# A change to a kernel

A Trainium2 kernel in Tile. Each change is traced through the code before it is run; then its result is given, and at the end why.

## The inputs

From the reference program:

~~~python
D_MODEL = 1024
BATCH = 1
SEQ = 1024
DEPTH = 2
CHUNK = 64
EPS = 1e-6
D_CONV = D_MODEL // 2
N_CONV_GROUPS = 4
CONV_WIDTH = 31
D_POOL = D_MODEL // 2
POOL_WINDOWS = (2, 4, 8, 16)
N_POOL_GROUPS = len(POOL_WINDOWS)
POOL_GROUP = D_POOL // N_POOL_GROUPS
HG_HEADS = 8
HG_DK = D_MODEL // HG_HEADS
HG_DV = HG_DK
D_HG = HG_HEADS * HG_DK
D_FF = -(-8 * D_MODEL // (3 * 256)) * 256
N_EVEN = (DEPTH + 1) // 2
N_ODD = DEPTH // 2
kernel_name = "hybrid_conformer_pool_hgrn2_trunk"
_drawn_inputs = setup_inputs
def setup_inputs(seed: int = 0) -> dict:
    key = jax.random.key(seed)
    ks = jax.random.split(key, 20)
    nrm = lambda k, shape, s: jax.random.normal(k, shape, jnp.float32) * s
    gain = lambda k, shape: 1.0 + 0.05 * jax.random.normal(k, shape, jnp.float32)
    d_in0 = 2 * D_CONV + D_POOL
    return {
        "x": jax.random.normal(ks[0], (BATCH, SEQ, D_MODEL), jnp.float32),
        "norm_mix_g": gain(ks[1], (DEPTH, D_MODEL)),
        "norm_ffn_g": gain(ks[2], (DEPTH, D_MODEL)),
        "final_g": gain(ks[3], (D_MODEL,)),
        "cp_w_in": nrm(ks[4], (N_EVEN, D_MODEL, d_in0), D_MODEL ** -0.5),
        "cp_dw_w": nrm(ks[5], (N_EVEN, CONV_WIDTH, D_CONV), CONV_WIDTH ** -0.5),
        "cp_dw_b": nrm(ks[6], (N_EVEN, D_CONV), 0.01),
        "cp_ln_g": gain(ks[7], (N_EVEN, D_CONV)),
        "cp_ln_b": nrm(ks[8], (N_EVEN, D_CONV), 0.01),
        "cp_pool_w": nrm(ks[9], (N_EVEN, N_POOL_GROUPS, POOL_GROUP, POOL_GROUP), POOL_GROUP ** -0.5),
        "cp_pool_scale": gain(ks[10], (N_EVEN, D_POOL)),
        "cp_w_out": nrm(ks[11], (N_EVEN, D_CONV + D_POOL, D_MODEL), (D_CONV + D_POOL) ** -0.5),
        "hg_w_in": nrm(ks[12], (N_ODD, D_MODEL, 4 * D_HG), D_MODEL ** -0.5),
        "hg_lb_logits": nrm(ks[13], (DEPTH, D_HG), 0.1),
        "hg_gn_g": gain(ks[14], (N_ODD, D_HG)),
        "hg_w_out": nrm(ks[15], (N_ODD, D_HG, D_MODEL), D_HG ** -0.5),
        "ffn_w1": nrm(ks[16], (DEPTH, D_MODEL, D_FF), D_MODEL ** -0.5),
        "ffn_w3": nrm(ks[17], (DEPTH, D_MODEL, D_FF), D_MODEL ** -0.5),
        "ffn_w2": nrm(ks[18], (DEPTH, D_FF, D_MODEL), D_FF ** -0.5),
    }
def setup_inputs(seed=0):
    import zlib
    import numpy as np
    out = dict(_drawn_inputs(seed))
    spreads = {}
    factors = {'cp_dw_b': 4.37, 'cp_ln_b': 8.0, 'hg_gn_g': 2.713}
    for name, (base, spread) in spreads.items():
        noise = np.random.default_rng([zlib.crc32(name.encode()), seed]).standard_normal(out[name].shape)
        drawn = base * np.exp(spread * noise) if base else spread * noise
        out[name] = __import__('jax').numpy.asarray(drawn.astype(out[name].dtype))
    for name, factor in factors.items():
        out[name] = (out[name] * factor).astype(out[name].dtype)
    return out
~~~

## The kernel

This version passes the check below. Parts that the changes do not touch are left out, as marked.

~~~python
from contextlib import ExitStack, nullcontext
import numpy as np
import concourse.bass as bass
import concourse.tile as tile
from concourse import mybir
from concourse._compat import with_exitstack
F32 = mybir.dt.float32
F32R = mybir.dt.float32r
I32 = mybir.dt.int32
U8 = mybir.dt.uint8
AF = mybir.ActivationFunctionType
ALU = mybir.AluOpType
AX = mybir.AxisListType
P = 128
T = 1024
D = 1024
KT = D // P
H = 512
NH = T // H
DCONV = 512
CW = 31
NC4 = DCONV // P
PAD = 32
DFF = 2816
NJ = DFF // P
HEADS = 8
EPS = 1e-6
PH = 4
PG = P // PH
PT = T // PH
PS = (CW - 2 + PH) // PH + 1
RSQRT_MAGIC = float(0x5F3759DF)
R_MIX, R_FFN, R_DWB, R_LNG, R_LNB, R_PSC, R_GN, R_LB, R_FIN, R_END = 0, 16, 32, 36, 40, 44, 48, 56, 72, 80
@with_exitstack
def trunk(ctx: ExitStack, tc: tile.TileContext, a, out):
    nc = tc.nc
    PSUM = bass.MemoryType.PSUM
    const = ctx.enter_context(tc.tile_pool(name="const", bufs=1))
    hpool = ctx.enter_context(tc.tile_pool(name="hpool", bufs=1))
    actp = ctx.enter_context(tc.tile_pool(name="actp", bufs=1))
    psg = ctx.enter_context(tc.tile_pool(name="psg", bufs=4, space=PSUM))
    psm = ctx.enter_context(tc.tile_pool(name="psm", bufs=4, space=PSUM))
    nacc = ctx.enter_context(tc.tile_pool(name="nacc", bufs=3))
    wpool = ctx.enter_context(tc.tile_pool(name="wpool", bufs=1))
    NACT, NRAW, NSPLIT = 48, 2, 3
    HI = 1_000_000
    def gbank(name):
        return psg.tile([P, H], F32, tag="g", name=name)
    def mbank(name):
        return psm.tile([P, H], F32, tag="m", name=name)
    def act(name):
        return actp.tile([P, H], F32R, tag="act", name=name, bufs=NACT)
    def f32(t):
        return t.bitcast(F32)
    ident = const.tile([P, P], F32, name="ident")
    prow = actp.tile([P, H], F32, tag="act", name="prow", bufs=NACT)[:R_END, :P]
    dwrow = actp.tile([P, H], F32, tag="act", name="dwrow", bufs=NACT)[:CW * NC4, :P]
    masks = const.tile([P, 9, 64], U8, name="masks")
    with tc.high_priority(offset=2 * HI):
        nc.scalar.dma_start(out=ident, in_=a["c_ident"])
        nc.scalar.dma_start(out=prow, in_=a["params"])
        nc.scalar.dma_start(out=dwrow, in_=a["cp_dw_w"][0].rearrange("j (c p) -> (j c) p", p=P))
    ones = const.tile([P, P], F32, name="ones")
    nc.vector.memset(ones, 1.0)
    ones_r = const.tile([P, P], F32R, name="ones_r")
    nc.vector.tensor_copy(ones_r, ones)
    prm = const.tile([P, R_END], F32, name="prm")
    dww = const.tile([P, CW, NC4], F32, name="dww")
    lb = const.tile([P, HEADS], F32, name="lb")
    oml = const.tile([P, HEADS], F32, name="oml")
    def setup_params():
        pt = mbank("pt_prm")
        nc.tensor.transpose(pt[:, :R_END], prow, ident[:R_END, :R_END])
        nc.vector.tensor_copy(prm, pt[:, :R_END])
    def setup_taps():
        pw = mbank("pt_dww")
        nc.tensor.transpose(pw[:, :CW * NC4], dwrow, ident[:CW * NC4, :CW * NC4])
        nc.vector.tensor_copy(dww.rearrange("p j c -> p (j c)"), pw[:, :CW * NC4])
    def setup_lower_bounds():
        l0, l1 = prm[:, R_LB:R_LB + 8], prm[:, R_LB + 8:R_LB + 16]
        e = const.tile([P, 2, HEADS], F32, name="lb_e")
        m = const.tile([P, HEADS], F32, name="lb_m")
        nc.vector.tensor_tensor(m, l0, l1, ALU.max)
        nc.vector.tensor_tensor(e[:, 0], l0, m, ALU.subtract)
        nc.vector.tensor_tensor(e[:, 1], l1, m, ALU.subtract)
        nc.scalar.activation(e, e, AF.Exp)
        nc.vector.tensor_tensor(m, e[:, 0], e[:, 1], ALU.add)
        nc.vector.reciprocal(m, m)
        nc.vector.tensor_tensor(e[:, 0], e[:, 0], m, ALU.mult)
        nc.vector.tensor_tensor(e[:, 1], e[:, 1], m, ALU.mult)
        nc.vector.tensor_tensor(m, e[:, 0], e[:, 1], ALU.add)
        nc.vector.tensor_tensor(lb, m, e[:, 0], ALU.subtract)
        nc.vector.tensor_scalar(oml, lb, -1.0, 1.0, ALU.mult, ALU.add)
    small = ctx.enter_context(tc.tile_pool(name="small", bufs=4))
    def rsqrt(v, n, name):
        y = small.tile([P, 8], F32, tag="rs_y", name=f"y_{name}")[:, :n]
        t = small.tile([P, 8], F32, tag="rs_t", name=f"t_{name}")[:, :n]
        nc.vector.tensor_scalar(y.bitcast(I32), v.bitcast(I32), -0.5, RSQRT_MAGIC, ALU.mult, ALU.add)
        for _ in range(3):
            nc.vector.scalar_tensor_tensor(t, y, -0.5, y, ALU.mult, ALU.mult)
            nc.vector.tensor_tensor(t, t, v, ALU.mult)
            nc.vector.scalar_tensor_tensor(y, t, 1.5, y, ALU.add, ALU.mult)
        return y
    def mean_rsqrt(ss, n, count, name):
        v = small.tile([P, 8], F32, tag="rs_v", name=f"v_{name}")[:, :n]
        nc.vector.tensor_scalar(v, ss, 1.0 / count, EPS, ALU.mult, ALU.add)
        return rsqrt(v, n, name)
    uid = [0]
    def load(src, shape, leng=None):
        uid[0] += 1
        i, n = uid[0], shape[0] * shape[1]
        raw = wpool.tile([P, 1024], F32, tag="wraw", name=f"wr{i}", bufs=NRAW)[:, :n]
        wh = wpool.tile([P, 1024], F32R, tag="wh", name=f"wh{i}", bufs=NSPLIT)[:, :n]
        wl = wpool.tile([P, 1024], F32R, tag="wl", name=f"wl{i}", bufs=NSPLIT)[:, :n]
        nc.sync.dma_start(out=raw.rearrange("p (a b) -> p a b", a=shape[0]), in_=src)
        nc.scalar.copy(wh, raw)
        (leng or nc.vector).tensor_tensor(wl, raw, f32(wh), ALU.subtract)
        v = lambda t: t.rearrange("p (a b) -> p a b", a=shape[0])
        return v(wh), v(wl)
    def cols(w, m0, nm=1, k0=0, nk=None):
        nk = nk or w.shape[0] // P
        return w[k0 * P:(k0 + nk) * P, m0 * P:(m0 + nm) * P].rearrange("(a p) b -> p a b", p=P), (nk, nm * P)
    last_product = []
    def gemm_steps(ps, w, mo, xs, start=True, stop=True, ks=None):
        wh, wl = w
        ks = list(ks if ks is not None else range(len(xs)))
        for i, k in enumerate(ks):
            xh, xl = xs[k]
            lh, ll = wh[:, k, mo * P:(mo + 1) * P], wl[:, k, mo * P:(mo + 1) * P]
            with tc.issue_after(last_product[0]) if i == 0 and last_product else nullcontext():
                nc.tensor.matmul(ps, lh, xh, start=start and i == 0, stop=False)
            nc.tensor.matmul(ps, lh, xl, start=False, stop=False)
            mm = nc.tensor.matmul(ps, ll, xh, start=False, stop=stop and i == len(ks) - 1)
            yield
        last_product[:] = [mm.ins]
    def gemm(*args, **kw):
        for _ in gemm_steps(*args, **kw):
            pass
    def split(src, name, scale=None, leng=None):
        hi, lo = act(f"{name}h"), act(f"{name}l")
        if scale is None:
            nc.scalar.copy(hi, src)
            (leng or nc.vector).tensor_tensor(lo, src, f32(hi), ALU.subtract)
        else:
            nc.scalar.activation(hi, src, AF.Copy, scale=scale)
            nc.vector.scalar_tensor_tensor(lo, src, scale, f32(hi), ALU.mult, ALU.subtract)
        return hi, lo
    hT = [[hpool.tile([P, H], F32, tag=f"h{k}_{hf}", name=f"h{k}_{hf}") for hf in range(NH)] for k in range(KT)]
    def staged(name):
        return actp.tile([P, H], F32, tag="act", name=name, bufs=NACT)
    def temp(name):
        return nacc.tile([P, H], F32, tag="tmp", name=name)
    def broadcast(y, name, bank=mbank):
        yh = small.tile([P, 4], F32R, tag="bc_h", name=f"yh_{name}")
        yl = small.tile([P, 4], F32, tag="bc_l", name=f"yl_{name}")
        nc.vector.tensor_copy(yh, y)
        nc.vector.tensor_tensor(yl, y, f32(yh), ALU.subtract)
        bc = bank(f"bc_{name}")
        for i, v in enumerate((f32(yh), yl)):
            dg = temp(f"dg{i}_{name}").bitcast(F32R)
            nc.vector.tensor_tensor(dg.rearrange("p (t q) -> p t q", q=P), ident.unsqueeze(1).to_broadcast([P, 4, P]),
                                    v.unsqueeze(2).to_broadcast([P, 4, P]), ALU.mult)
            nc.tensor.matmul(bc, ones_r, dg, start=i == 0, stop=i == 1)
        return bc
    class Norm:
        def __init__(self, name, grow, last=False):
            self.name, self.grow, self.last = name, grow, last
            self.acc, self.n = [None] * NH, [0] * NH
            self.xs = [[None] * KT for _ in range(NH)]
        def gather(self, k, hf):
            g = prm[:, self.grow + k:self.grow + k + 1]
            if self.n[hf] == 0:
                self.acc[hf] = nacc.tile([P, H], F32, tag="nacc", name=f"nacc_{self.name}{hf}", bufs=2)
                nc.scalar.activation(self.acc[hf], hT[k][hf], AF.Square)
            else:
                sq = temp(f"sq_{self.name}{k}_{hf}")
                nc.scalar.activation(sq, hT[k][hf], AF.Square)
                (nc.vector if self.last else nc.gpsimd).tensor_tensor(self.acc[hf], self.acc[hf], sq, ALU.add)
            self.n[hf] += 1
            if self.last:
                nc.scalar.activation(hT[k][hf], hT[k][hf], AF.Copy, scale=g)
            else:
                self.xs[hf][k] = split(hT[k][hf], f"hn_{self.name}{k}_{hf}", scale=g)
        def rstd(self, hf):
            ps = mbank(f"ss_{self.name}{hf}")
            for t in range(4):
                nc.tensor.matmul(ps[:, t:t + 1], self.acc[hf][:, t * P:(t + 1) * P], ones[:, 0:1], start=True, stop=True)
            return mean_rsqrt(ps[:, :4], 4, D, f"{self.name}{hf}")
        def rows(self, hf, y):
            ps = broadcast(y, f"{self.name}{hf}")
            bc = nacc.tile([P, H], F32, tag="nacc", name=f"bcs_{self.name}{hf}", bufs=2)
            nc.scalar.copy(bc, ps)
            return bc
    def add_residual(k, hf, ps):
        nc.vector.tensor_tensor(hT[k][hf], hT[k][hf], ps, ALU.add)
    def layer0_mixer(norm_next):
        with tc.tile_pool(name="m0", bufs=2, reuse_waits="tile") as pool:
            xs = [[None] * KT for _ in range(NH)]
            rs, ys = [None] * NH, [None] * NH
            def load_x(hf):
                xt = []
                for t in range(4):
                    xt.append([staged(f"x{hf}_{t}_{i}") for i in range(2)])
                    for i in range(2):
                        nc.sync.dma_start(out=xt[t][i], in_=a["x"][0, hf * H + t * P:hf * H + (t + 1) * P, i * H:(i + 1) * H])
                return xt
            def squares(hf, xt):
                v = small.tile([P, 8], F32, tag="x_ss", name=f"x_ss{hf}", bufs=2)
                for t in range(4):
                    for i in range(2):
                        nc.scalar.activation(temp(f"xq{hf}_{t}_{i}"), xt[t][i], AF.Square,
                                             accum_out=v[:, 4 * i + t:4 * i + t + 1])
                return v
            def row_norms(hf, v):
                nc.vector.tensor_tensor(v[:, :4], v[:, :4], v[:, 4:], ALU.add)
                ys[hf] = mean_rsqrt(v[:, :4], 4, D, f"x{hf}")
                ps = broadcast(ys[hf], f"x{hf}")
                rs[hf] = nacc.tile([P, H], F32, tag="nacc", name=f"bcs_x{hf}", bufs=2)
                nc.scalar.copy(rs[hf], ps)
            def transpose_in(hf, xt, k, bank=mbank):
                ps = bank(f"xT{hf}_{k}")
                for t in range(4):
                    o = k % 4 * P
                    nc.tensor.transpose(ps[:, t * P:(t + 1) * P], xt[t][k // 4][:, o:o + P], ident)
                return ps
            def keep(hf, k, ps):
                xs[hf][k] = split(ps, f"hn0_{k}_{hf}", scale=prm[:, R_MIX + k:R_MIX + k + 1])
            def hold(hf, k, ps):
                if k % 2:
                    nc.vector.tensor_copy(hT[k][hf], ps)
                else:
                    nc.scalar.copy(hT[k][hf], ps)
            ats = [None] * NC4
            def glu_tile(c):
                if c < NC4 - 1:
                    at = pool.tile([P, PAD + T], F32, tag="a", name=f"a{c}", bufs=2)
                    nc.gpsimd.memset(at[:, :PAD], 0.0)
                else:
                    at = [staged(f"a{c}_{i}") for i in range(2)]
                ats[c] = at
                return at
            def glu(at, c, wv, wg, halves=range(NH)):
                pvs = []
                for hf in halves:
# ... lines 245 to 247 left out
                for hf, pv in zip(halves, pvs):
# ... lines 249 to 252 left out
                    nc.scalar.activation(sg, sg, AF.Sigmoid)
                    if c < NC4 - 1:
                        o = at[:, PAD + hf * H:PAD + (hf + 1) * H]
                        nc.vector.tensor_tensor(o, pv, rs[hf], ALU.mult)
                        nc.vector.tensor_tensor(o, o, sg, ALU.mult)
                        continue
                    v = temp(f"av{c}_{hf}s")
                    nc.vector.tensor_tensor(v, pv, rs[hf], ALU.mult)
                    v, sg = (x.rearrange("p (t r) -> p t r", r=PH) for x in (v, sg))
                    for i in range(2):
                        o = at[i].rearrange("p (r t) -> p t r", r=2)[:, hf * PT // 2:(hf + 1) * PT // 2, :]
                        nc.vector.tensor_tensor(o, v[:, :, 2 * i:2 * i + 2], sg[:, :, 2 * i:2 * i + 2], ALU.mult)
            w_in = a["cp_w_in"][0]
            w_out = a["cp_w_out"][0]
            with tc.high_priority(offset=2 * HI):
                x0 = load_x(0)
                setup_params()
                setup_taps()
                wv = load(*cols(w_in, 0), leng=nc.gpsimd)
                at = glu_tile(0)
                v0 = squares(0, x0)
                pend = [(0, k, transpose_in(0, x0, k, gbank if 3 < k < 7 else mbank)) for k in range(KT)]
                for p in pend:
                    keep(*p)
                wg = load(*cols(w_in, 4), leng=nc.gpsimd)
                x1 = load_x(1)
                for p in pend:
                    hold(*p)
                for k in range(KT):
                    ps = transpose_in(1, x1, k)
                    keep(1, k, ps)
# ... lines 284 to 293 left out
            band = pool.tile([P, 2, NC4, P], F32, name="band", bufs=1)
            nc.sync.dma_start(out=band, in_=a["c_band"].rearrange("p (b g t) -> p b g t", b=2, t=P))
            bprev = pool.tile([P, NC4, 16], F32, name="bprev", bufs=1)
            nc.sync.dma_start(out=bprev, in_=a["c_bprev"].rearrange("p (g t) -> p g t", t=16))
            yc = [pool.tile([P, T], F32, tag=f"y{c}", name=f"y{c}", bufs=1) for c in range(NC4)]
            ybuf = [[y[:, hf * H:(hf + 1) * H] for hf in range(NH)] for y in yc]
            def tap(at, j, t0, n):
                o = PAD - CW + 1 + j + t0
                return at[:, o:o + n]
            def conv(c, t0, n):
                acc, at = yc[c][:, t0:t0 + n], ats[c]
                for j in range(CW):
                    if j == 0:
                        nc.vector.tensor_scalar(acc, tap(at, j, t0, n), dww[:, j, c:c + 1],
                                                prm[:, R_DWB + c:R_DWB + c + 1], ALU.mult, ALU.add)
                    else:
                        nc.vector.scalar_tensor_tensor(acc, tap(at, j, t0, n), dww[:, j, c:c + 1], acc,
                                                       ALU.mult, ALU.add)
            traw = pool.tile([P, PH * PS * PH], F32, name="traw", bufs=1)
            nc.sync.dma_start(out=traw, in_=a["conv_taps"])
            taps = [pool.tile([P, PH * PS * PH], F32, name=f"taps{z}", bufs=1) for z in "hl"]
            nc.scalar.copy(taps[0].bitcast(F32R), traw)
            nc.vector.tensor_tensor(taps[1], traw, taps[0], ALU.subtract)
            diag = pool.tile([P, PG], F32, name="diag", bufs=1)
# ... lines 318 to 334 left out
            def conv_blocks(i, n):
                uid[0] += 1
                w = []
                for t, z in zip(taps, "hl"):
                    m = wpool.tile([P, 1024], F32R, tag=f"w{z}", name=f"cw{z}{i}", bufs=NSPLIT)[:, :n * P]
                    nc.gpsimd.tensor_tensor(
                        m.rearrange("p (a b) -> p a b", b=PG), diag.unsqueeze(1).to_broadcast([P, n * PH, PG]),
                        t[:, i * PH:(i + n) * PH].unsqueeze(2).to_broadcast([P, n * PH, PG]), ALU.mult)
                    w.append(m.rearrange("p (a b) -> p a b", b=P))
                return w
# ... lines 345 to 372 left out
            def project_a(c):
                with tc.high_priority(offset=HI):
                    wv, wg = load(*cols(w_in, c)), load(*cols(w_in, 4 + c))
                    glu(glu_tile(c), c, wv, wg)
# ... lines 377 to 381 left out
            with tc.high_priority(offset=HI):
# ... lines 383 to 385 left out
                def project_u(g, hf):
                    if hf == 0:
                        wu = load(*cols(w_in, 8 + g))
                        wp = pool.tile([P, P], F32, tag="wp", name=f"wp{g}", bufs=2)
                        nc.sync.dma_start(out=wp, in_=a["cp_pool_w"][0, g])
                        us["w"] = wu, wp
                    wu, wp = us["w"]
                    pu = gbank(f"u{g}_{hf}")
                    gemm(pu, wu, 0, xs[hf])
                    u = temp(f"u{g}_{hf}")
                    nc.scalar.copy(u, pu)
                    us[g, hf] = u, wp
                def map_u(g, hf):
                    u, wp = us[g, hf]
                    ps = mbank(f"uw{g}_{hf}")
                    for t in range(4):
                        nc.tensor.matmul(ps[:, t * P:(t + 1) * P], u[:, t * P:(t + 1) * P], wp, start=True, stop=True)
                    v = staged(f"v{g}_{hf}")
                    for t in range(4):
                        nc.scalar.activation(v[:, t * P:(t + 1) * P], ps[:, t * P:(t + 1) * P], AF.Copy,
                                             scale=ys[hf][:, t:t + 1])
                    vs[g, hf] = v
                def mean_u(g, hf):
                    v = vs[g, hf]
                    ps = mbank(f"um{g}_{hf}")
                    for t in range(4):
                        first = hf == 0 and t == 0
                        o = ps[:, t * P:(t + 1) * P]
                        nc.tensor.matmul(o, v[:, t * P:(t + 1) * P], band[:, 0 if first else 1, g], start=True, stop=first)
                        if not first:
                            pv = v[:, (t - 1) * P:t * P] if t else vs[g, 0][:, 3 * P:]
                            nc.tensor.matmul(o[:, :16], pv, bprev[:, g], start=False, stop=True)
                    ps_[hf][g] = split(ps, f"p{g}_{hf}", scale=prm[:, R_PSC + g:R_PSC + g + 1])
# ... lines 419 to 439 left out
            for hf in range(NH):
# ... lines 441 to 444 left out
                with tc.high_priority(offset=HI + HI // 2):
# ... lines 446 to 460 left out
                    bc = broadcast(y, f"ln{hf}")
                    for c in range(NC4):
                        t = temp(f"ly{hf}_{c}")
                        nc.vector.tensor_tensor(t, ybuf[c][hf], bc, ALU.mult)
                        nc.scalar.activation(t, t, AF.Silu, scale=prm[:, R_LNG + c:R_LNG + c + 1],
                                             bias=prm[:, R_LNB + c:R_LNB + c + 1])
                        as_[hf][c] = split(t, f"a{c}_{hf}")
            for hf in range(NH):
                for m2 in range(4):
                    wo = load(*cols(w_out, 2 * m2, 2, 0, 4))
                    for mo in range(2):
                        po = gbank(f"oa{m2}_{mo}_{hf}")
                        gemm(po, wo, mo, as_[hf])
                        add_residual(2 * m2 + mo, hf, po)
                        norm_next.gather(2 * m2 + mo, hf)
            setup_lower_bounds()
    BLOCKS = [2, 4, 4, 4, 4, 4]
    def ffn(layer, norm, norm_next, done=None):
        w1, w3, w2 = a["ffn_w1"][layer], a["ffn_w3"][layer], a["ffn_w2"][layer]
        nm = f"f{layer}"
        xs = norm.xs
        rs = [None] * NH
        j0 = 0
        for b, nb in enumerate(BLOCKS):
            hid = [[None] * nb for _ in range(NH)]
            for j in range(j0, j0 + nb):
                u1, u3 = load(*cols(w1, j)), load(*cols(w3, j))
                for hf in range(NH):
                    p1, p3 = gbank(f"{nm}p1_{j}_{hf}"), gbank(f"{nm}p3_{j}_{hf}")
                    gemm(p1, u1, 0, xs[hf])
                    if j == 0:
                        y = norm.rstd(hf)
                    gemm(p3, u3, 0, xs[hf])
                    if j == 0:
                        rs[hf] = norm.rows(hf, y)
                    s, u = temp(f"{nm}s{j}_{hf}"), temp(f"{nm}u{j}_{hf}")
                    nc.vector.tensor_tensor(s, p1, rs[hf], ALU.mult)
                    nc.scalar.activation(s, s, AF.Silu)
                    nc.vector.tensor_tensor(u, p3, rs[hf], ALU.mult)
                    nc.vector.tensor_tensor(s, s, u, ALU.mult)
                    hid[hf][j - j0] = split(s, f"{nm}g{j}_{hf}")
            last = b == len(BLOCKS) - 1
            per = 8 // nb
            def down(mg, hf, w):
                for mo in range(per):
                    po = gbank(f"{nm}o{b}_{mg}_{mo}_{hf}")
                    gemm(po, w, mo, hid[hf])
                    add_residual(mg + mo, hf, po)
                    if last:
                        norm_next.gather(mg + mo, hf)
            for halves in ([0], [1]) if last else (range(NH),):
                for mg in range(0, KT, per):
                    w = load(*cols(w2, mg, per, j0, nb))
                    for hf in halves:
                        down(mg, hf, w)
                if last and done is not None:
                    done(halves[0])
            j0 += nb
    def hgrn(pool, norm, norm_next):
        w_in, w_out = a["hg_w_in"][0], a["hg_w_out"][0]
        xs = norm.xs
        rs, ys = [None] * NH, [None] * NH
        state = [None] * HEADS
        def tl(tag, name, bufs):
            return pool.tile([P, H], F32, tag=tag, name=name, bufs=bufs)
        BEFORE = {0: 7, 2: 4, 4: 5, 6: 3, "k": 2, "S": 2, "o": 1, "T": 8}
        OUT_AT = {3: ([0, 1],), 7: ([2, 3], [4, 5])}
        def project(hd, tiles):
            F, Q, K, G, V = tiles
            pf = [None] * NH
            def forget(hf):
                if hd == 0:
                    rs[hf] = norm.rows(hf, ys[hf])
                f = tl("F", f"F{hd}_{hf}", 2)
                nc.vector.tensor_tensor(f, pf[hf], rs[hf], ALU.mult)
                nc.scalar.activation(f, f, AF.Sigmoid)
                nc.vector.tensor_scalar(f, f, oml[:, hd:hd + 1], lb[:, hd:hd + 1], ALU.mult, ALU.add)
                k = tl("K", f"K{hd}_{hf}", 2)
                nc.vector.tensor_scalar(k, f, -1.0, 1.0, ALU.mult, ALU.add)
                F[hf], K[hf] = f, k
            w = load(*cols(w_in, 8 + hd))
            for hf in range(NH):
                pf[hf] = gbank(f"pf{hd}_{hf}")
                yield from gemm_steps(pf[hf], w, 0, xs[hf])
                if hd == 0:
                    ys[hf] = norm.rstd(hf)
                    if hf:
                        forget(0)
                else:
                    forget(hf)
            w = load(*cols(w_in, hd))
            for hf in range(NH):
                ps = gbank(f"pq{hd}_{hf}")
                yield from gemm_steps(ps, w, 0, xs[hf])
                if hd == 0 and hf == 0:
                    forget(1)
                Q[hf] = tl("Q", f"Q{hd}_{hf}", 2)
                nc.vector.tensor_tensor(Q[hf], ps, rs[hf], ALU.mult)
            w = load(*cols(w_in, 16 + hd))
            for hf in range(NH):
                ps = gbank(f"pi{hd}_{hf}")
                yield from gemm_steps(ps, w, 0, xs[hf])
                vt = temp(f"VT{hd}_{hf}")
                nc.scalar.copy(vt, ps)
                pv = mbank(f"pV{hd}_{hf}")
                for c in range(4):
                    nc.tensor.transpose(pv[:, c * P:(c + 1) * P], vt[:, c * P:(c + 1) * P], ident)
                V[hf] = tl("V", f"V{hd}_{hf}", 3)
                for c in range(4):
                    nc.scalar.activation(V[hf][:, c * P:(c + 1) * P], pv[:, c * P:(c + 1) * P], AF.Copy,
                                         scale=ys[hf][:, c:c + 1])
            w = load(*cols(w_in, 24 + hd))
            for hf in range(NH):
                ps = gbank(f"pg{hd}_{hf}")
                yield from gemm_steps(ps, w, 0, xs[hf])
                G[hf] = tl("G", f"G{hd}_{hf}", 2)
                nc.vector.tensor_tensor(G[hf], ps, rs[hf], ALU.mult)
                sg = temp(f"sg{hd}_{hf}")
                nc.scalar.activation(sg, G[hf], AF.Sigmoid)
                nc.vector.tensor_tensor(G[hf], G[hf], sg, ALU.mult)
        def recur(hd, hf, late, F, Q, K, G, V):
            nm = f"{hd}_{hf}"
            ch = [slice(c * P, (c + 1) * P) for c in range(4)]
            pd = mbank(f"pd{nm}")
            for c in range(4):
                nc.tensor.matmul(pd[:, ch[c]], K[:, ch[c]], Q[:, ch[c]], start=True, stop=True)
            S = tl("S", f"S{nm}", 1)
            nc.vector.tensor_tensor(S.rearrange("p (c q) -> p c q", q=P), pd.rearrange("p (c q) -> p c q", q=P),
                                    ident.unsqueeze(1).to_broadcast([P, 4, P]), ALU.mult)
            nc.vector.tensor_tensor(Q, Q, F, ALU.mult)
            tot = F
            for lv in range(0, 6, 2):
# ... lines 593 to 596 left out
                M = pool.tile([P, 3, H // 2], F32, tag="M", name=f"M{nm}_{lv}", bufs=1)
                m1 = M[:, 1].rearrange("p (b two n) -> p b two n", two=2, n=n)
                def mult(o, x, i):
                    nc.vector.tensor_tensor(o, x, t4[:, :, i:i + 1].to_broadcast([P, nb, x.shape[2]]), ALU.mult)
# ... lines 601 to 617 left out
                u2 = small.tile([P, 2 * nb], F32, tag=f"tot{lv}", name=f"tot{nm}_{lv}", bufs=1)
                nc.vector.tensor_tensor(u2, t2[:, :, 0], t2[:, :, 1], ALU.mult)
                u2 = u2.rearrange("p (b two) -> p b two", two=2)
                nt = small.tile([P, nb], F32, tag=f"tot{lv + 1}", name=f"tot{nm}_{lv + 1}", bufs=1)
# ... lines 622 to 638 left out
            for c in range(4):
                nc.tensor.matmul(pl[:64, c * 64:(c + 1) * 64], kv[:, c, 0, :], qv[:, c, 1, :], start=True, stop=True)
            nc.scalar.copy(sv[:64, :, 1, :], pl[:64, :256].rearrange("p (c n) -> p c n", n=64))
            nc.vector.tensor_tensor(qv[:, :, 1, :], qv[:, :, 1, :], tv[:, :, 0:1].to_broadcast([P, 4, 64]), ALU.mult)
            nc.vector.tensor_tensor(kv[:, :, 0, :], kv[:, :, 0, :], tv[:, :, 1:2].to_broadcast([P, 4, 64]), ALU.mult)
            nt = small.tile([P, 4], F32, tag="tot6", name=f"tot{nm}_6", bufs=2)
            nc.vector.tensor_tensor(nt, tv[:, :, 0], tv[:, :, 1], ALU.mult)
            tot = nt
            yield BEFORE["k"]
            pk = mbank(f"pk{nm}")
            for c in range(4):
                nc.tensor.transpose(pk[:, ch[c]], K[:, ch[c]], ident)
            kt = temp(f"KT{nm}")
            nc.scalar.copy(kt, pk)
            yield BEFORE["S"]
            pS = mbank(f"pS{nm}")
            nst = 4 if hf == 0 else 3
            for c in range(nst):
                nc.tensor.matmul(pS[:, ch[c]], kt[:, ch[c]], V[:, ch[c]], start=True, stop=True)
            st = tl("st", f"st{nm}", 2)
            before = [state[hd]]
            for c in range(nst):
                if before[-1] is None:
                    nc.vector.tensor_copy(st[:, ch[c]], pS[:, ch[c]])
                else:
                    nc.vector.scalar_tensor_tensor(st[:, ch[c]], before[-1], tot[:, c:c + 1], pS[:, ch[c]],
                                                   ALU.mult, ALU.add)
                before.append(st[:, ch[c]])
            state[hd] = before[-1]
            yield BEFORE["o"]
            po = mbank(f"po{nm}")
            for c in range(4):
                s0 = before[c]
                nc.tensor.matmul(po[:, ch[c]], S[:, ch[c]], V[:, ch[c]], start=True, stop=s0 is None)
                if s0 is not None:
                    nc.tensor.matmul(po[:, ch[c]], Q[:, ch[c]], s0, start=False, stop=True)
            sq = temp(f"osq{nm}")
            nc.scalar.activation(sq, po, AF.Square)
            ss = small.tile([P, 4], F32, tag="oss", name=f"oss{nm}", bufs=2)
            nc.vector.tensor_reduce(ss, sq.rearrange("p (c q) -> p c q", q=P), AX.X, ALU.add)
            y = mean_rsqrt(ss, 4, P, f"o{nm}")
            on = temp(f"on{nm}")
            nc.vector.tensor_tensor(on.rearrange("p (c q) -> p c q", q=P), po.rearrange("p (c q) -> p c q", q=P),
                                    y.unsqueeze(2).to_broadcast([P, 4, P]), ALU.mult)
            def gate():
                pT = mbank(f"poT{nm}")
                for c in range(4):
                    nc.tensor.transpose(pT[:, ch[c]], on[:, ch[c]], ident)
                og = temp(f"og{nm}")
                nc.vector.scalar_tensor_tensor(og, pT, prm[:, R_GN + hd:R_GN + hd + 1], G, ALU.mult, ALU.mult)
                ogs[hf][hd] = split(og, f"og{nm}")
            late.append(gate)
        ogs = [[None] * HEADS for _ in range(NH)]
        def project_out(hds, halves, final=False):
            n = len(hds)
            per = 8 // n
            for mg in range(0, KT, per):
                w = load(*cols(w_out, mg, per, hds[0], n))
                for mo in range(per):
                    for hf in halves:
                        po = gbank(f"ho{hds[0]}_{mg}_{mo}_{hf}")
                        yield from gemm_steps(po, w, mo, [ogs[hf][h] for h in hds])
                        add_residual(mg + mo, hf, po)
                        if final:
                            norm_next.gather(mg + mo, hf)
        def new_tiles():
            return [[None] * NH for _ in range(5)]
        def filler(hd, tiles):
            if hd + 1 < HEADS:
                yield from project(hd + 1, tiles)
            for hds in OUT_AT.get(hd, ()):
                yield from project_out(hds, range(NH))
        pr = new_tiles()
        for _ in project(0, pr):
            pass
        for hd in range(HEADS):
            nxt = new_tiles()
            fill = filler(hd, nxt)
            late, due = [], []
            def advance(n):
                for _ in range(n):
                    next(fill, None)
                    for d in list(due):
                        d[0] -= 1
                        if d[0] <= 0:
                            due.remove(d)
                            d[1]()
            for hf in range(NH):
                for n in recur(hd, hf, late, *(x[hf] for x in pr)):
                    advance(n)
                due += [[BEFORE["T"], g] for g in late]
                late.clear()
            while due:
                advance(1)
            for _ in fill:
                pass
            pr = nxt
        for hf in range(NH):
            for _ in project_out([6, 7], [hf], True):
                pass
    def finish(pool, norm, hf):
        y = norm.rstd(hf)
        for t in range(4):
            ob = pool.tile([P, D], F32, tag="ob", name=f"ob{hf}_{t}", bufs=5)
            for g in range(2):
                ps = mbank(f"fo{hf}_{t}_{g}")
                for i in range(4):
                    nc.tensor.transpose(ps[:, i * P:(i + 1) * P], hT[4 * g + i][hf][:, t * P:(t + 1) * P], ident)
                o = ob[:, g * H:(g + 1) * H]
                if g:
                    nc.scalar.activation(o, ps, AF.Copy, scale=y[:, t:t + 1])
                else:
                    nc.vector.tensor_scalar(o, ps, y[:, t:t + 1], None, ALU.mult)
            nc.sync.dma_start(out=out[0, hf * H + t * P:hf * H + (t + 1) * P, :], in_=ob)
    n_f0, n_m1, n_f1 = Norm("nf0", R_FFN), Norm("nm1", R_MIX + 8), Norm("nf1", R_FFN + 8)
    n_out = Norm("no", R_FIN, last=True)
    layer0_mixer(n_f0)
    ffn(0, n_f0, n_m1)
    with tc.tile_pool(name="m1", bufs=3, reuse_waits="tile") as pool:
        hgrn(pool, n_m1, n_f1)
    with tc.tile_pool(name="f1", bufs=3, reuse_waits="tile") as pool:
        ffn(1, n_f1, n_out, lambda hf: finish(pool, n_out, hf))
def _level_masks():
    s, i = np.arange(P)[:, None], np.arange(64)
    m = np.zeros((P, 9, 64), np.float32)
    for lv in range(3):
        n = 4 ** lv
        t = (i // n) * 2 * n + n + i % n
        m[:, 3 * lv] = (s // (2 * n) == t // (2 * n)) & (s % (2 * n) < n)
        t = (i // (2 * n)) * 4 * n + 2 * n + i % (2 * n)
        same = s // (4 * n) == t // (4 * n)
        m[:, 3 * lv + 1] = same & (s % (4 * n) // n == 1)
        m[:, 3 * lv + 2] = same & (s % (4 * n) // n == 0)
    return m.reshape(P, 9 * 64)
def _bands():
    s, t = np.arange(P)[:, None], np.arange(P)[None, :]
    own, prev = np.zeros((P, 2, NC4, P)), np.zeros((P, NC4, 16))
    for g in range(NC4):
        w = 2 << g
        inside = (s <= t) & (s > t - w)
        own[:, 0, g] = inside / np.minimum(t + 1, w) - (s == t)
        own[:, 1, g] = inside / w - (s == t)
        prev[:, g] = (s - P > t - w)[:, :16] / w
    return own.reshape(P, -1).astype(np.float32), prev.reshape(P, -1).astype(np.float32)
def _conv_taps(w):
    m = np.zeros((PH, PG, PH, PS, PH), w.dtype)
    for r in range(PH):
        for k in range(PS):
            for o in range(PH):
                lag = PH * k + o - r
                if 0 <= lag < CW:
                    m[r, :, :, k, o] = w[CW - 1 - lag].reshape(PH, PG).T
    return m.reshape(P, PH * PS * PH)
_INS = ["x", "cp_w_in", "cp_dw_w", "cp_pool_w", "cp_w_out", "hg_w_in", "hg_w_out", "ffn_w1", "ffn_w3", "ffn_w2"]
_PARAMS = ["norm_mix_g", "norm_ffn_g", "cp_dw_b", "cp_ln_g", "cp_ln_b", "cp_pool_scale", "hg_gn_g", "hg_lb_logits",
           "final_g"]
def kernel(**inputs):
# ... lines 796 to 805 left out
    for n, v in arrays.items():
        feed[f"in_{n}"] = v
        aps[n] = nc.dram_tensor(f"in_{n}", v.shape, mybir.dt.from_np(v.dtype), kind="ExternalInput").ap()
    out = nc.dram_tensor("out_0", (1, T, D), F32, kind="ExternalOutput").ap()
# ... lines 810 to 814 left out
~~~

## The check

Each version is built for the chip and then run in the instruction-level simulator with its race detector on. The run must end, and the outputs must be finite and agree with the reference within bounds. A version can fail by a data race, a semaphore race, a deadlock, NaN or inf, wrong values, a read of memory that it has not written, or a refusal by the build. The simulator fills memory that was never written with NaN and refuses most reads of bytes that still belong to an earlier tile. Tile gives a tile its slot at its first write; tiles of one tag take their slots in the order in which the code first writes them, while other ready work may be reordered; a deadlock over slots is found when the kernel is built.

## Change 1, to the kernel above

~~~diff
--- before.py
+++ after.py
@@ -60,19 +60,17 @@
         nc.scalar.dma_start(out=ident, in_=a["c_ident"])
         nc.scalar.dma_start(out=prow, in_=a["params"])
         nc.scalar.dma_start(out=dwrow, in_=a["cp_dw_w"][0].rearrange("j (c p) -> (j c) p", p=P))
-    ones = const.tile([P, P], F32, name="ones")
-    nc.vector.memset(ones, 1.0)
-    ones_r = const.tile([P, P], F32R, name="ones_r")
-    nc.vector.tensor_copy(ones_r, ones)
+    ones_r = const.tile([P, P], F32R, name="ones")
+    ones = f32(ones_r)
+    nc.scalar.activation(ones_r, ident, AF.Identity, scale=0.0, bias=1.0)
     prm = const.tile([P, R_END], F32, name="prm")
-    dww = const.tile([P, CW, NC4], F32, name="dww")
     lb = const.tile([P, HEADS], F32, name="lb")
     oml = const.tile([P, HEADS], F32, name="oml")
     def setup_params():
         pt = mbank("pt_prm")
         nc.tensor.transpose(pt[:, :R_END], prow, ident[:R_END, :R_END])
         nc.vector.tensor_copy(prm, pt[:, :R_END])
-    def setup_taps():
+    def setup_taps(dww):
         pw = mbank("pt_dww")
         nc.tensor.transpose(pw[:, :CW * NC4], dwrow, ident[:CW * NC4, :CW * NC4])
         nc.vector.tensor_copy(dww.rearrange("p j c -> p (j c)"), pw[:, :CW * NC4])
@@ -165,34 +163,40 @@
     class Norm:
         def __init__(self, name, grow, last=False):
             self.name, self.grow, self.last = name, grow, last
-            self.acc, self.n = [None] * NH, [0] * NH
+            self.acc = [None] * NH
             self.xs = [[None] * KT for _ in range(NH)]
-        def gather(self, k, hf):
+        def gather(self, k, hf, t0=0, n=H):
             g = prm[:, self.grow + k:self.grow + k + 1]
-            if self.n[hf] == 0:
-                self.acc[hf] = nacc.tile([P, H], F32, tag="nacc", name=f"nacc_{self.name}{hf}", bufs=2)
-                nc.scalar.activation(self.acc[hf], hT[k][hf], AF.Square)
+            t = slice(t0, t0 + n)
+            h = hT[k][hf][:, t]
+            if k == 0:
+                if t0 == 0:
+                    self.acc[hf] = nacc.tile([P, H], F32, tag="nacc", name=f"nacc_{self.name}{hf}", bufs=2)
+                nc.scalar.activation(self.acc[hf][:, t], h, AF.Square)
             else:
-                sq = temp(f"sq_{self.name}{k}_{hf}")
-                nc.scalar.activation(sq, hT[k][hf], AF.Square)
-                (nc.vector if self.last else nc.gpsimd).tensor_tensor(self.acc[hf], self.acc[hf], sq, ALU.add)
-            self.n[hf] += 1
+                sq = temp(f"sq_{self.name}{k}_{hf}_{t0}")[:, :n]
+                nc.scalar.activation(sq, h, AF.Square)
+                acc = self.acc[hf][:, t]
+                (nc.vector if self.last else nc.gpsimd).tensor_tensor(acc, acc, sq, ALU.add)
             if self.last:
-                nc.scalar.activation(hT[k][hf], hT[k][hf], AF.Copy, scale=g)
+                nc.scalar.activation(h, h, AF.Copy, scale=g)
             else:
-                self.xs[hf][k] = split(hT[k][hf], f"hn_{self.name}{k}_{hf}", scale=g)
-        def rstd(self, hf):
-            ps = mbank(f"ss_{self.name}{hf}")
-            for t in range(4):
-                nc.tensor.matmul(ps[:, t:t + 1], self.acc[hf][:, t * P:(t + 1) * P], ones[:, 0:1], start=True, stop=True)
-            return mean_rsqrt(ps[:, :4], 4, D, f"{self.name}{hf}")
+                self.xs[hf][k] = split(h, f"hn_{self.name}{k}_{hf}", scale=g)
+        def rstd(self, hf, t0=0, n=H):
+            nt = n // P
+            ps = mbank(f"ss_{self.name}{hf}_{t0}")
+            for t in range(nt):
+                o = t0 + t * P
+                nc.tensor.matmul(ps[:, t:t + 1], self.acc[hf][:, o:o + P], ones[:, 0:1], start=True, stop=True)
+            return mean_rsqrt(ps[:, :nt], nt, D, f"{self.name}{hf}_{t0}")
         def rows(self, hf, y):
             ps = broadcast(y, f"{self.name}{hf}")
             bc = nacc.tile([P, H], F32, tag="nacc", name=f"bcs_{self.name}{hf}", bufs=2)
             nc.scalar.copy(bc, ps)
             return bc
-    def add_residual(k, hf, ps):
-        nc.vector.tensor_tensor(hT[k][hf], hT[k][hf], ps, ALU.add)
+    def add_residual(k, hf, ps, t0=0, n=H):
+        h = hT[k][hf][:, t0:t0 + n]
+        nc.vector.tensor_tensor(h, h, ps, ALU.add)
     def layer0_mixer(norm_next):
         with tc.tile_pool(name="m0", bufs=2, reuse_waits="tile") as pool:
             xs = [[None] * KT for _ in range(NH)]
@@ -267,7 +271,8 @@
             with tc.high_priority(offset=2 * HI):
                 x0 = load_x(0)
                 setup_params()
-                setup_taps()
+                dww = pool.tile([P, CW, NC4], F32, name="dww", bufs=1)
+                setup_taps(dww)
                 wv = load(*cols(w_in, 0), leng=nc.gpsimd)
                 at = glu_tile(0)
                 v0 = squares(0, x0)
@@ -475,12 +480,15 @@
                         norm_next.gather(2 * m2 + mo, hf)
             setup_lower_bounds()
     BLOCKS = [2, 4, 4, 4, 4, 4]
+    LAST_STEPS = (2, 4, 6)
+    LAST_SPANS = [[(0, 0, H)], [(1, 0, H // 2)], [(1, H // 2, H // 2)]]
     def ffn(layer, norm, norm_next, done=None):
         w1, w3, w2 = a["ffn_w1"][layer], a["ffn_w3"][layer], a["ffn_w2"][layer]
         nm = f"f{layer}"
         xs = norm.xs
         rs = [None] * NH
         j0 = 0
+        pending = iter(())
         for b, nb in enumerate(BLOCKS):
             hid = [[None] * nb for _ in range(NH)]
             for j in range(j0, j0 + nb):
@@ -501,20 +509,32 @@
                     hid[hf][j - j0] = split(s, f"{nm}g{j}_{hf}")
             last = b == len(BLOCKS) - 1
             per = 8 // nb
-            def down(mg, hf, w):
+            def down(mg, hf, w, t0=0, n=H):
                 for mo in range(per):
-                    po = gbank(f"{nm}o{b}_{mg}_{mo}_{hf}")
-                    gemm(po, w, mo, hid[hf])
-                    add_residual(mg + mo, hf, po)
+                    po = gbank(f"{nm}o{b}_{mg}_{mo}_{hf}_{t0}")[:, :n]
+                    gemm(po, w, mo, [tuple(x[:, t0:t0 + n] for x in xhl) for xhl in hid[hf]])
+                    add_residual(mg + mo, hf, po, t0, n)
+                    if mg + mo in LAST_STEPS:
+                        next(pending, None)
                     if last:
-                        norm_next.gather(mg + mo, hf)
-            for halves in ([0], [1]) if last else (range(NH),):
+                        norm_next.gather(mg + mo, hf, t0, n)
+            if not last:
+                spans = [[(0, 0, H), (1, 0, H)]]
+            elif done is None:
+                spans = [[(0, 0, H)], [(1, 0, H)]]
+            else:
+                spans = LAST_SPANS
+            for span in spans:
                 for mg in range(0, KT, per):
                     w = load(*cols(w2, mg, per, j0, nb))
-                    for hf in halves:
-                        down(mg, hf, w)
+                    for sp in span:
+                        down(mg, sp[0], w, *sp[1:])
                 if last and done is not None:
-                    done(halves[0])
+                    for _ in pending:
+                        pass
+                    pending = done(*span[0])
+            for _ in pending:
+                pass
             j0 += nb
     def hgrn(pool, norm, norm_next):
         w_in, w_out = a["hg_w_in"][0], a["hg_w_out"][0]
@@ -525,8 +545,35 @@
             return pool.tile([P, H], F32, tag=tag, name=name, bufs=bufs)
         BEFORE = {0: 7, 2: 4, 4: 5, 6: 3, "k": 2, "S": 2, "o": 1, "T": 8}
         OUT_AT = {3: ([0, 1],), 7: ([2, 3], [4, 5])}
+        V = [[None] * NH for _ in range(HEADS)]
+        def values(pair, hf):
+            hds = range(2 * pair, 2 * pair + 2)
+            for hd in hds:
+                V[hd][hf] = tl("V", f"V{hd}_{hf}", 4)
+            ps = [gbank(f"pv{pair}_{hf}_{i}") for i in range(2)]
+            for k in range(KT):
+                if k % 4 == 0:
+                    w = load(*cols(w_in, 16 + 2 * pair, 2, k, 4))
+                wh, wl = (x[:, k % 4, :] for x in w)
+                for t in range(4):
+                    o = ps[t // 2][:, t % 2 * 2 * P:(t % 2 + 1) * 2 * P]
+                    xh, xl = (x[:, t * P:(t + 1) * P] for x in xs[hf][k])
+                    with tc.issue_after(last_product[0]) if k == 0 else nullcontext():
+                        mm = nc.tensor.matmul(o, xh, wh, start=k == 0 and t % 2 == 0, stop=False)
+                    nc.tensor.matmul(o, xh, wl, start=False, stop=False)
+                    nc.tensor.matmul(o, xl, wh, start=False, stop=k == KT - 1 and t % 2 == 1)
+                    last_product[:] = [mm.ins]
+                    if t % 2:
+                        yield
+            for t in range(4):
+                for i, hd in enumerate(hds):
+                    o = (t % 2 * 2 + i) * P
+                    nc.scalar.activation(V[hd][hf][:, t * P:(t + 1) * P], ps[t // 2][:, o:o + P], AF.Copy,
+                                         scale=ys[hf][:, t:t + 1])
         def project(hd, tiles):
-            F, Q, K, G, V = tiles
+            F, Q, K, G = tiles
+            if hd % 2:
+                yield from values(hd // 2, 1)
             pf = [None] * NH
             def forget(hf):
                 if hd == 0:
@@ -556,19 +603,8 @@
                     forget(1)
                 Q[hf] = tl("Q", f"Q{hd}_{hf}", 2)
                 nc.vector.tensor_tensor(Q[hf], ps, rs[hf], ALU.mult)
-            w = load(*cols(w_in, 16 + hd))
-            for hf in range(NH):
-                ps = gbank(f"pi{hd}_{hf}")
-                yield from gemm_steps(ps, w, 0, xs[hf])
-                vt = temp(f"VT{hd}_{hf}")
-                nc.scalar.copy(vt, ps)
-                pv = mbank(f"pV{hd}_{hf}")
-                for c in range(4):
-                    nc.tensor.transpose(pv[:, c * P:(c + 1) * P], vt[:, c * P:(c + 1) * P], ident)
-                V[hf] = tl("V", f"V{hd}_{hf}", 3)
-                for c in range(4):
-                    nc.scalar.activation(V[hf][:, c * P:(c + 1) * P], pv[:, c * P:(c + 1) * P], AF.Copy,
-                                         scale=ys[hf][:, c:c + 1])
+            if hd % 2 == 0:
+                yield from values(hd // 2, 0)
             w = load(*cols(w_in, 24 + hd))
             for hf in range(NH):
                 ps = gbank(f"pg{hd}_{hf}")
@@ -578,7 +614,7 @@
                 sg = temp(f"sg{hd}_{hf}")
                 nc.scalar.activation(sg, G[hf], AF.Sigmoid)
                 nc.vector.tensor_tensor(G[hf], G[hf], sg, ALU.mult)
-        def recur(hd, hf, late, F, Q, K, G, V):
+        def recur(hd, hf, late, F, Q, K, G):
             nm = f"{hd}_{hf}"
             ch = [slice(c * P, (c + 1) * P) for c in range(4)]
             pd = mbank(f"pd{nm}")
@@ -654,7 +690,7 @@
             pS = mbank(f"pS{nm}")
             nst = 4 if hf == 0 else 3
             for c in range(nst):
-                nc.tensor.matmul(pS[:, ch[c]], kt[:, ch[c]], V[:, ch[c]], start=True, stop=True)
+                nc.tensor.matmul(pS[:, ch[c]], kt[:, ch[c]], V[hd][hf][:, ch[c]], start=True, stop=True)
             st = tl("st", f"st{nm}", 2)
             before = [state[hd]]
             for c in range(nst):
@@ -669,7 +705,7 @@
             po = mbank(f"po{nm}")
             for c in range(4):
                 s0 = before[c]
-                nc.tensor.matmul(po[:, ch[c]], S[:, ch[c]], V[:, ch[c]], start=True, stop=s0 is None)
+                nc.tensor.matmul(po[:, ch[c]], S[:, ch[c]], V[hd][hf][:, ch[c]], start=True, stop=s0 is None)
                 if s0 is not None:
                     nc.tensor.matmul(po[:, ch[c]], Q[:, ch[c]], s0, start=False, stop=True)
             sq = temp(f"osq{nm}")
@@ -702,7 +738,7 @@
                         if final:
                             norm_next.gather(mg + mo, hf)
         def new_tiles():
-            return [[None] * NH for _ in range(5)]
+            return [[None] * NH for _ in range(4)]
         def filler(hd, tiles):
             if hd + 1 < HEADS:
                 yield from project(hd + 1, tiles)
@@ -736,19 +772,22 @@
         for hf in range(NH):
             for _ in project_out([6, 7], [hf], True):
                 pass
-    def finish(pool, norm, hf):
-        y = norm.rstd(hf)
-        for t in range(4):
+    def finish(pool, norm, hf, t0, n):
+        y = norm.rstd(hf, t0, n)
+        for i in range(n // P):
+            if i % 2 == 0:
+                yield
+            t = t0 // P + i
             ob = pool.tile([P, D], F32, tag="ob", name=f"ob{hf}_{t}", bufs=5)
             for g in range(2):
                 ps = mbank(f"fo{hf}_{t}_{g}")
-                for i in range(4):
-                    nc.tensor.transpose(ps[:, i * P:(i + 1) * P], hT[4 * g + i][hf][:, t * P:(t + 1) * P], ident)
+                for k in range(4):
+                    nc.tensor.transpose(ps[:, k * P:(k + 1) * P], hT[4 * g + k][hf][:, t * P:(t + 1) * P], ident)
                 o = ob[:, g * H:(g + 1) * H]
                 if g:
-                    nc.scalar.activation(o, ps, AF.Copy, scale=y[:, t:t + 1])
+                    nc.scalar.activation(o, ps, AF.Copy, scale=y[:, i:i + 1])
                 else:
-                    nc.vector.tensor_scalar(o, ps, y[:, t:t + 1], None, ALU.mult)
+                    nc.vector.tensor_scalar(o, ps, y[:, i:i + 1], None, ALU.mult)
             nc.sync.dma_start(out=out[0, hf * H + t * P:hf * H + (t + 1) * P, :], in_=ob)
     n_f0, n_m1, n_f1 = Norm("nf0", R_FFN), Norm("nm1", R_MIX + 8), Norm("nf1", R_FFN + 8)
     n_out = Norm("no", R_FIN, last=True)
@@ -757,7 +796,7 @@
     with tc.tile_pool(name="m1", bufs=3, reuse_waits="tile") as pool:
         hgrn(pool, n_m1, n_f1)
     with tc.tile_pool(name="f1", bufs=3, reuse_waits="tile") as pool:
-        ffn(1, n_f1, n_out, lambda hf: finish(pool, n_out, hf))
+        ffn(1, n_f1, n_out, lambda *span: finish(pool, n_out, *span))
 def _level_masks():
     s, i = np.arange(P)[:, None], np.arange(64)
     m = np.zeros((P, 9, 64), np.float32)
~~~

### Trace

**Step 1. The hunks in order.**
- Constants: `ones`/`ones_r` become one F32R tile, written by ACT from `ident`. `dww` leaves `const`.
- - `Norm`: `gather` and `rstd`, and outside the class `add_residual`, take a column span `t0, n`. The counter `self.n` becomes the test `k == 0`.
- `layer0_mixer`: `dww` is now a tile of pool `m0`.
- `ffn`: layer 1's last block runs three spans, and `finish` becomes a generator stepped at k = 2, 4, 6.
- `hgrn`: `values(pair, hf)` computes V for two heads without transposes. Tag "V" goes from 3 to 4 slots, and `tiles` from five lists to four.
- `finish`: takes `t0, n`, yields before each two row tiles, and indexes `y` by `i`.

**Step 2. `ones`.** `nc.scalar.activation(ones_r, ident, AF.Identity, scale=0.0, bias=1.0)` gives 0·x + 1. `ident` is 0 or 1 from its DMA, so no NaN enters. The Trainium skill (ScalarE: Activation LUTs) gives `func(scale * in + bias)`, with immediates allowed for both. The tile is written as F32R, which suits `matmul(bc, ones_r, dg)`. `rstd` reads the same bytes through `f32(ones_r)`, and `f32` is defined above that line. Both names are views of one tile, so the dependency on the ACT write is tracked.

**Step 3. `dww`.** It is allocated before `setup_taps(dww)`, which fills all 124 columns from `pt_dww`. `conv` reads it by closure in the same function, inside the pool's `with`. No printed reader lies outside `layer0_mixer`.

**Step 4. `gather` without a counter.** Does every caller start with k = 0? The mixer visits `2 * m2 + mo` from 0, `project_out` visits `mg + mo` from 0 for its single half, and `ffn` visits `mg + mo` from 0. So `acc[hf]` is assigned before any add. For hf 1 in layer 1, (t0 = 0, k = 0) creates the tile. At t0 = 256, k = 0 squares into columns 256:512 of the same tile. Every column is therefore written before it is accumulated or read.

**Step 5. PSUM flags in `values`.** Bank `ps[0]` takes t = 0 in columns 0:256 and t = 1 in 256:512; `ps[1]` takes t = 2 and 3. At k = 0 only t = 0 and t = 2 carry start. Would the missing start for t = 1 accumulate stale data? The Trainium skill (PSUM) says a `first_mm` matmul clears the bits of the whole 2 KiB bank, and a later write without it overwrites where the bit is clear. So t = 1 overwrites, provided it follows t = 0's start.

Could the scheduler swap them, as their columns are disjoint? At k = 0 each t runs under `issue_after(last_product[0])`, and `last_product[:] = [mm.ins]` holds the preceding t's first matmul. Thus t = 1 is queued behind the start of t = 0, and t = 3 behind that of t = 2. The `wl` and `xl` products write the same columns as their own `mm` and follow it. Matmuls complete in program order, by the TensorE page. A middle trip (k = 4, t = 1) has start False and adds; the last (k = 7, t = 1) has stop, once per bank. The flags hold.

**Step 6. Shapes and layout.** `cols(w_in, 16 + 2 * pair, 2, k, 4)` is 4 × 256 = 1024 columns, exactly a `wraw` tile. It loads at k = 0 and k = 4, and `k % 4` indexes it. `xh` is [128, 128 tokens] and `wh` [128, 256], so the output is tokens × two heads. The reader's offset `(t % 2 * 2 + i) * P` selects block t % 2, head i. For t = 3, i = 1 that is 384:512 of `ps[1]`. This matches, and the scale `ys[hf][:, t:t + 1]` is per token, as the removed code had it.

**Step 7. Is V written before it is read?** `project(0)` runs to its end first and writes V0_0 and V1_0. V0_1 comes from `project(1)`, the filler of head 0, which begins with `values(0, 1)`: 16 yields, then the writes on the 17th `next`. `recur(0, 0)` advances by its BEFORE entries, 7+4+5+3+2+2+1 = 24. Lines of `recur` are left out, so the yields for 0, 2, 4 and 6 are not all visible. `recur(0, 1)` adds more advances before its `pS`. With the named entries, V0_1 is emitted before `recur(0, 1)` begins. Head 6 is identical with `values(3, 1)`; head 7 finds V7_1 already written. `ys[1]` is set in `project(0)`.

**Step 8. Slots of "V".** Four live tiles: V0_0, V1_0, V0_1, V1_1. `values(1, 0)` runs in head 1's filler and needs two slots; V0_0 and V0_1 had their last readers in head 0. `values(1, 1)` runs in head 2's filler, after V1_0 and V1_1 were last read. Every release comes from earlier code, so there is no cycle. `values` holds two of four `psg` banks, and its generator is the only user at that time. For odd heads F, K and Q are written later than before, which eases their two slots.

**Step 9. Space in the `m1` phase.** The limit is about 208 KiB.
- `const`: 512+576+512+320+32+32+64+32 = 2080.
- `hpool` 32768, `actp` 98304, `nacc` 10240, `wpool` 32768.
- `small`: rs tags 384, bc tags 256, `x_ss` 64, tot0–tot5 2016 (taking nb = 128, 32, 8), `tot6` 64, `oss` 64: 2848.
- `m1`: F, Q, K, G two each, V 4, S 1, st 2 = 15 × 2048 = 30720, plus M 3072.

The sum is 212800, which leaves almost nothing. The growth of 2048 is mostly paid for by the removed `ones` and `dww` (about 1 KiB). A tile in the left-out part of `recur` could upset this; none is printed. The sum fits, narrowly.

**Step 10. The last block of `ffn(1)`.** `down` reads `pending` from the enclosing scope, so it sees each rebinding. Span (0, 0, 512) steps the empty iterator, then `done(0, 0, 512)` makes a generator. In span (1, 0, 256), k = 2 runs `rstd`, k = 4 row tiles 0 and 1, k = 6 tiles 2 and 3. Span (1, 256, 256) steps `rstd` at k = 2 and tiles 0, 1 at k = 4. The closing `for _ in pending` emits tiles 2 and 3 of half 1. All eight output rows of tiles are written once.

Does `finish` read `hT` before its scaling? It is created only after all eight gathers of its span. While (1, 0, 256) is being finished, writes go to `hT[k][1][:, 256:]`, disjoint from columns 0:256. `y` has n // P columns, `i` is 0..1 or 0..3, and `t = t0 // P + i` gives 2, 3 for the last span. `po[:, :n]` is 256 wide, with matching `x[:, t0:t0 + n]` operands.

**Step 11. `nacc` slots.** `acc[0]` and `acc[1]` replace `rs[0]` and `rs[1]`, whose last readers are in the last `j`, earlier in the code. No later tile of that tag is needed in layer 1, so holding `acc[1]` over two spans blocks nothing.

**Step 12. Weighing.** No fault was found. The riskiest new access is t = 1's startless matmul at k = 0, closed by `issue_after(last_product[0])` together with `last_product[:] = [mm.ins]`. The remaining doubt is the narrow margin, a build refusal if an unseen tile exceeds it. The forecast is that the version passes.

Verdict before the run: it passes the check (chance of passing: 86 in 100).

### Result

The version passed the check.

## Why change 1 passed

A near version read memory that it had not written, or went out of bounds:

~~~text
RuntimeError: Attempt to read data for sbuf tensor V0_1_7680 (id: 904) accessed memory that's potentially conflicting with
  - y0_533 (line 303, id: 126)
~~~

From that version to this one:

~~~diff
--- before.py
+++ after.py
@@ -573,4 +573,6 @@
         def project(hd, tiles):
             F, Q, K, G = tiles
+            if hd % 2:
+                yield from values(hd // 2, 1)
             pf = [None] * NH
             def forget(hf):
@@ -602,5 +604,6 @@
                 Q[hf] = tl("Q", f"Q{hd}_{hf}", 2)
                 nc.vector.tensor_tensor(Q[hf], ps, rs[hf], ALU.mult)
-            yield from values(hd // 2, hd % 2)
+            if hd % 2 == 0:
+                yield from values(hd // 2, 0)
             w = load(*cols(w_in, 24 + hd))
             for hf in range(NH):
~~~

The easiest place to break is the emission order of V's second half. `recur(0, 1)` reads `V[hd][hf]` for `pS`, but V0_1 is written by `values(0, 1)` inside `project(1)`, which, until both halves of head 0 are done, advances only by the `next(fill, None)` calls that the yields of `recur` ask for.

The passing line is `if hd % 2:` with `yield from values(hd // 2, 1)` at the head of `project`. `values` yields 16 times and writes V on the 17th `next`. `recur(0, 0)` gives 7+4+5+3+2+2+1 = 24, if its left-out lines yield the entries 0, 2, 4 and 6 once each, so V0_1 is emitted before `recur(0, 1)` begins.

The near version ran `values(hd // 2, hd % 2)` after F and Q. Those four gemms yield 8 each, 32 in all, so the V writes came on the 49th `next`. The `pS` of `recur(0, 1)` is emitted after 24+23 = 47. The read stood ahead of its writer, and Tile's dependencies follow code order.

The message names that tile, `V0_1_7680`, and says its bytes may conflict with `y0_533`, likely the mixer's conv tile `y0` from the closed pool. The deciding rule comes from the code's yield counts together with the check's refusal of reads of an earlier tile's bytes. A chip run of the near version: not run.

The trace in hindsight. The forecast was right. Step 7 decided it: V0_1 is written on the 17th `next`, within the 24 of `recur(0, 0)`. That count rested partly on left-out lines of `recur`; the pass and the near version's message agree with it.

Step 9 is false in "mostly paid for": the removed `ones` (512 bytes) and `dww` (496 bytes, padded to 512) make 1024 of 2048, half. Its total of 212800 recounts correctly with small tiles taken at 32 bytes, but the margin of 192 is only rough, and the sizes of tot0 to tot5 use `nb` from left-out lines. The build's acceptance settles the space doubt. Step 2's contents of `ident` also come from left-out lines. The simulator pass accepts the startless matmul of step 5, without settling it for a chip.

To carry over. When a generator that fills gaps produces a tile the current recurrence reads, count its yields up to the write and compare them with the advances made before the first read; here 17 against 47 passed, and 49 against 47 did not.
